# A change to a kernel

A Trainium2 kernel in raw Bass. Each change is traced through the code before it is run; then its result is given, and at the end why.

## The inputs

From the reference program:

~~~python
D_MODEL = 1024
BATCH = 1
SEQ = 256
DEPTH = 1
ATT_HEAD_DIM = 128
ATT_HEADS = 8
ATT_WIDTH = ATT_HEADS * ATT_HEAD_DIM
MOBA_BLOCK = 256
MOBA_TOPK = 3
MOBA_QCHUNK = 64
REL_BUCKETS = 32
REL_MAX_DIST = 2048
MLSTM_HEADS = 4
MLSTM_WIDTH = D_MODEL
MLSTM_HEAD_DIM = MLSTM_WIDTH // MLSTM_HEADS
MLSTM_CHUNK = 64
QKV_BLOCK = 4
CONV_WIDTH = 4
MIX_WIDTH = ATT_WIDTH + MLSTM_WIDTH
IN_COLS = 4 * ATT_WIDTH + 2 * MLSTM_WIDTH
RMS_EPS = 1e-6
LN_EPS = 1e-5
_first_inputs = first_inputs
_narrow_inputs = first_inputs
CHUNK = 64
Q_BLOCK = 128
HEAD_DIM = 64
N_DIFF_HEADS = 4
N_SB_HEADS = 8
DIFF_WIDTH = N_DIFF_HEADS * 2 * HEAD_DIM
SB_WIDTH = N_SB_HEADS * HEAD_DIM
MIX_WIDTH_2 = DIFF_WIDTH + SB_WIDTH
IN_WIDTH = 3 * MIX_WIDTH_2
D_FF = 4 * D_MODEL
ROPE_THETA = 10000.0
NORM_EPS = 1e-6
N_MOD = 6
DEPTH_3 = 2
MEM_LEN = 256
MEM_HEADS = 4
MEM_WIDTH = MEM_HEADS * HEAD_DIM
MIX_WIDTH_3 = D_MODEL
CONV_CH = MIX_WIDTH_3 - MEM_WIDTH
CONV_WIDTH_3 = 31
SWA_Q_HEADS = 12
WINDOW = 128
def setup_inputs(seed=0):
    out = dict(first_inputs(seed))
    for name, value in second_inputs(seed + 1).items():
        if name != "x":
            out[name + "_2"] = value
    for name, value in third_inputs(seed + 2).items():
        if name != "x":
            out[name + "_3"] = value
    return out
def setup_inputs(seed=0):
    import zlib
    import numpy as np
    out = dict(_drawn_inputs(seed))
    spreads = {}
    factors = {'mix_norm_g_2': 6.391,
     'lambda_q1_2': 3.499,
     'lambda_k1_2': 3.386,
     'lambda_k2_2': 3.326,
     'diff_subln_g_2': 3.196,
     'ffn_norm_g_2': 3.861,
     'mem_norm_g_3': 2.861,
     'mem_k_norm_g_3': 4.863,
     'cv_memq_norm_g_3': 5.591,
     'sw_k_norm_g_3': 2.979,
     'sw_memq_norm_g_3': 6.935}
    for name, (base, spread) in spreads.items():
        noise = np.random.default_rng([zlib.crc32(name.encode()), seed]).standard_normal(out[name].shape)
        drawn = base * np.exp(spread * noise) if base else spread * noise
        out[name] = jnp.asarray(drawn.astype(out[name].dtype))
    for name, factor in factors.items():
        out[name] = (out[name] * factor).astype(out[name].dtype)
    return out
~~~

## The kernel

This version passes the check below. Parts that the changes do not touch are left out, as marked.

~~~python
from contextlib import ExitStack
import numpy as np
import concourse.bass as bass
from concourse import mybir
F32 = mybir.dt.float32
F32R = mybir.dt.float32r
I32 = mybir.dt.int32
ALU = mybir.AluOpType
ACT = mybir.ActivationFunctionType
AX = mybir.AxisListType.X
P = 128
S = 256
NT = S // P
D = 1024
# ... lines 15 to 20 left out
CONV, CONVW = 768, 31
CC = CONV // P
# ... lines 23 to 31 left out
RING = 7
PIECE = 2048
# ... lines 34 to 49 left out
SPLIT_SLOTS = 3
# ... lines 51 to 109 left out
    at, out, n = {}, [], 0
    parts = {k: parts[k] for k in EARLY + tuple(k for k in parts if k not in EARLY)}
    for k, a in parts.items():
        at[k] = (n, n + a.shape[1])
# ... lines 114 to 118 left out
        self.name, self.sem, self.val, self.base = name, sem, val, base
# ... lines 120 to 139 left out
    def sig(self, name, *key, by=1):
        self.n[name] = self.n.get(name, 0) + by
        self.seen[(name,) + key] = self.n[name]
        return Signal(name, self.sem(name), self.value(name, self.n[name]), self.n[name])
    def at(self, name, *key):
        v = self.known.seen[(name,) + key] if self.known else 1
        return self.sem(name), self.value(name, v)
# ... lines 147 to 173 left out
    def free(self, *key):
        n = self.number(*key)
        name = f"drained{n % 4}"
        self.c.n[name] = max(self.c.n.get(name, 0), n // 4 + 1)
        return Signal(name, self.c.sem(name), self.c.value(name, n // 4 + 1), n // 4 + 1)
    def emptied(self, *key):
        n = self.number(*key)
        name = f"drained{n % 4}"
        return self.c.sem(name), self.c.value(name, n // 4 + 1)
class Stream:
# ... lines 184 to 186 left out
    def free(self, key, signal):
        n = self.number[key]
        self.freed[n] = (signal.name, signal.base)
    def half_free(self, hp, signal):
        self.halves[hp] = (signal.name, signal.base)
    def half_wait(self, hp, ahead=0):
# ... lines 193 to 205 left out
    def place(self, key):
        return self.known.landing[key][0] if self.known else 0
# ... lines 208 to 211 left out
    def ready(self, key):
        s, v = self.known.landing[key] if self.known else (0, 16)
        return self.c.sem(f"landed{s}"), v
def program(nc, A, out, const_at, known=None, upto=9):
    c = Count(known[0] if known else None)
    J = Jobs(c, known[1] if known else None)
    W = Stream(c, known[2] if known else None)
    ctx = ExitStack()
    with ctx:
# ... lines 221 to 224 left out
        def sb(name, *shape, dt=F32):
            return ctx.enter_context(nc.sbuf_tensor(name, [P, *shape], dt))
# ... lines 227 to 232 left out
        ident, ones = C("ident"), C("ones")
        with ExitStack() as phase:
            ring_r = phase.enter_context(nc.sbuf_tensor("ring_r", [P, RING, PIECE], F32R))
        ring = sb("ring", RING, PIECE)
        xres = sb("xres", NT, D)
        with ExitStack() as phase:
            nrm_r = phase.enter_context(nc.sbuf_tensor("nrm_r", [P, NT, D], F32R))
        nrm = sb("nrm", NT, D)
        wide = sb("wide", D)
        vcol = sb("vcol", 4, P)
        st = sb("st", 64)
# ... lines 244 to 268 left out
        with ExitStack() as phase:
            def sa(name, *shape):
                return phase.enter_context(nc.sbuf_tensor(name, [P, *shape], F32))
# ... lines 272 to 276 left out
            junk = sa("junk", D)
        with ExitStack() as phase:
            def sp_(name, *shape, dt=F32R):
                return phase.enter_context(nc.sbuf_tensor(name, [P, *shape], dt))
            rows_hi_last = sp_("rows_hi_last", 2, D)
            mix1_lo = sp_("mix1_lo", 16, S)
            d_lo = sp_("d_lo", SPLIT_SLOTS, PIECE // 2)
            rows_hi_odd = sp_("rows_hi_odd", D)
            sp_("units_10_and_11", 2 * 1024, dt=F32)
            mix1_hi = sp_("mix1_hi", 8, S)
            sp_("units_14_and_15", 2 * 1024, dt=F32)
            d_hi = sp_("d_hi", SPLIT_SLOTS, PIECE // 2)
            dT_lo = sp_("dT_lo", KC, S)
            sp_("over_probT", 2, 512, dt=F32)
            dT_hi = sp_("dT_hi", KC, S)
        with ExitStack() as phase:
            def se(name, *shape, dt=F32):
                return phase.enter_context(nc.sbuf_tensor(name, [P, *shape], dt))
            w_hi, w_lo = se("w_hi", SPLITS, PIECE // 2, dt=F32R), se("w_lo", SPLITS, PIECE // 2, dt=F32R)
            with ExitStack() as inner:
                def sf(name, *shape, dt=F32R):
                    return inner.enter_context(nc.sbuf_tensor(name, [P, *shape], dt))
                sf("units_12_to_15", 4 * 1024, dt=F32)
                hT_hi, hT_lo = sf("hT_hi", KC, S), sf("hT_lo", KC, S)
                f_hi, f_lo = sf("f_hi", 4, 512), sf("f_lo", 4, 512)
        with ExitStack() as phase:
            def sm(name, *shape, dt=F32R):
                return phase.enter_context(nc.sbuf_tensor(name, [P, *shape], dt))
# ... lines 305 to 307 left out
            ey_hi, ey_lo, ey = sm("ey_hi", D), sm("ey_lo", D), sm("ey", D, dt=F32)
# ... lines 309 to 312 left out
        acc = [ctx.enter_context(nc.psum_tensor(f"sum{i}", [P, 512], F32)) for i in range(4)]
        hparts = [junk[:, 0:512], nrm[:, 0, 0:512], junk[:, 512:1024], nrm[:, 0, 512:1024]]
        relrow = nc.dram_tensor("relrow", (P, HEADS1, 511), F32, kind="Internal").ap()
        hrows = nc.dram_tensor("hrows", (S + P, D), F32, kind="Internal").ap()
        xrows = nc.dram_tensor("xrows", (S + P, D), F32, kind="Internal").ap()
# ... lines 318 to 325 left out
        mix1_hi = [mix1_hi[:, h, :] for h in range(8)] + [nrm_r[:, j, q * S:(q + 1) * S] for q in range(4) for j in range(2)]
        even, odd = (d_hi[:, 0, :], d_hi[:, 1, :]), (d_hi[:, 2, :], rows_hi_odd[:, :])
# ... lines 328 to 330 left out
        qT, kT, vt = U(12, 8, S), U(0, 8, S), U(10, NT, D)
        xmT, xcT, vm = U(12, 8, S), U(2, 8, S), U(10, NT, D)
# ... lines 333 to 339 left out
        gm, gf = U(15, D), U(14, D)
# ... lines 341 to 344 left out
        def tile(stage):
            return dlogit if stage in ("d", "dd") else logit
        memkT, memv = U(15, 2, S), U(15, NT, 256, off=512)
        memx, memT = U(12, NT, D), U(12, KC, S)
        uT, cT = U(0, CC, S), U(2, CC, S)
# ... lines 350 to 355 stand in the diff
        ffa = {"ff": U(15, 2, 512), "dn": U(12, 2, 512)}
        hsq = U(7, 2, 512)
        rsw = U(11, 2, 512)
        swq, swk = U(0, 6, S), U(2, 2, S)
        swv = U(3, NT, 256)
# ... lines 361 to 398 left out
        def _(sp):
# ... lines 400 to 404 left out
            def piece(key, *loads):
# ... lines 406 to 409 left out
                if base[0] is not None:
# ... lines 411 to 413 left out
                    if i < 0:
                        name, v = W.known.freed[n - RING] if W.known else ("piece_used", 1)
                        sp.wait_ge(c.sem(name), v)
                elif n >= RING:
                    name, v = W.known.freed[n - RING] if W.known else ("piece_used", 1)
                    sp.wait_ge(c.sem(name), c.value(name, v))
                for dst, src in loads:
                    sp.dma_start(dst(ring[:, s, :]), src).then_inc(c.sem(f"landed{s}"), 16)
                    W.slot[s] += 16
                W.landing[key] = (s, W.slot[s])
            def shaped(a, b, lo=0, hi=None):
                return lambda slot: slot[:, 0:a * b].rearrange("p (a b) -> p a b", a=a)[:, :, lo:b if hi is None else hi]
# ... lines 426 to 432 left out
            def chunk_rows(name, w, k):
                piece((name, k), (shaped(2, D), w.rearrange("(k p) n -> p k n", p=P)[:, 2 * k:2 * k + 2, :]))
# ... lines 435 to 524 left out
        def _(pe):
# ... lines 526 to 543 left out
            def free(keys, signal):
                for k in keys:
                    W.free(k, signal)
# ... lines 547 to 594 left out
            def in_half(hp):
# ... lines 596 to 601 left out
                pe.wait_ge(*c.at("d_lo", hp))
                hi, lo = (w[:, hp % SPLIT_SLOTS, :].rearrange("p (k n) -> p k n", k=2) for w in (d_hi, d_lo))
# ... lines 604 to 625 left out
            def sum_rows(stage, name, n, mixT, ready=lambda k: None, ks=None, first=0, last_=None):
                last_ = n - 1 if last_ is None else last_
                for k in ks or range(n):
                    w = landed((name, k)).rearrange("p (k n) -> p k n", k=2)
                    ready(k)
                    for t in range(NT):
                        for h in range(2):
                            for j in range(2):
                                last = mm(acc[2 * t + h][:, :], mixT[:, 2 * k + j, t * P:(t + 1) * P],
                                          w[:, j, h * 512:(h + 1) * 512], start=(k == first and j == 0), stop=(k == last_ and j == 1))
                            if k == last_ and t + h < 2:
                                last.then_inc(c.sig("sums", stage, 2 * t + h).sem, 1)
                    s = c.sig("piece_used", stage, k)
                    last.then_inc(s.sem, 1)
                    free([(name, k)], s)
# ... lines 641 to 806 left out
            def b1_out(k):
                first, last_ = k == B1_ORDER_OUT[0], k == B1_ORDER_OUT[-1]
                lo = ring_r[:, W.place(("w_out", k)), :].rearrange("p (k n) -> p k n", k=2)
                for t in range(NT):
                    for h in range(2):
                        for j in range(2):
# ... lines 813 to 815 left out
                            m_hi, m_lo = (x[:, t * P:(t + 1) * P] for x in (mix1_hi[2 * k + j], mix1_lo[:, 2 * k + j, :]))
                            hi, cs = rows_hi[k][j], slice(h * 512, (h + 1) * 512)
# ... lines 818 to 820 left out
                        if last_ and t + h < 2:
                            last.then_inc(c.sig("sums", "b1", 2 * t + h).sem, 1)
# ... lines 823 to 949 left out
            def ffn(stage):
                def split(hp):
                    pe.wait_ge(*c.at("ff_lo", stage, hp))
                    return w_hi[:, hp % SPLITS, :], w_lo[:, hp % SPLITS, :]
# ... lines 954 to 959 left out
                for p, (name, g) in enumerate(FFN[stage]):
# ... lines 961 to 965 left out
                    if rows:
                        if g == n - 1:
                            for x in range(2 * NT):
                                t, h = x // 2, x % 2
                                for half in range(2):
                                    hi, lo = split(2 * p + half)
# ... lines 972 to 977 left out
                                if x < 3:
                                    last.then_inc(c.sig("sums", stage, x).sem, 1)
                            continue
                        for half in range(2):
                            hp = 2 * p + half
                            hi, lo = split(hp)
# ... lines 984 to 990 left out
                    else:
                        for half in range(2):
                            hp = 2 * p + half
                            hi, lo = split(hp)
                            hi, lo = (w.rearrange("p (k n) -> p k n", k=4) for w in (hi, lo))
# ... lines 996 to 1031 left out
            turn_x("cv")
# ... lines 1033 to 1055 left out
            cols_T("cvp", "cv_in", 2 * CONV, 256, fresh="cv")
            cols_T("cvp", "cv_in", CONV, 256)
            head_rms("cvq2", 1)
            cols_T("cvp", "cv_in", 0, 256)
# ... lines 1060 to 1064 left out
            cols_T("cvp", "cv_in", CONV + 256, 256)
# ... lines 1066 to 1069 left out
            cols_T("cvp", "cv_in", 256, 256)
# ... lines 1071 to 1073 left out
            cols_T("cvp", "cv_in", CONV + 512, 256)
            cm_out(1)
            cols_T("cvp", "cv_in", 512, 256)
            pe.wait_ge(*J.emptied("cvp", 2))
            for n, (k, d) in enumerate(CONV_TAPS):
                pe.wait_ge(*c.at("tap_ready", n))
                mm(acc[k - 4][:, d:S], diag[:, n % DIAGS, :], uT[:, k, 0:S - d], start=(d == 0), stop=(d == CONVW - 1))\
                    .then_inc(c.sig("tap_used", n).sem, 1)
            b = J.fill(pe, "cmean")
            for k in range(CC):
                pe.wait_ge(*c.at("cmean_in", k))
                last = mm(ps[b][:, 0:S], ones, cT[:, k, :], start=(k == 0), stop=(k == CC - 1))
# ... lines 1086 to 1088 left out
            w = landed(("cv_out", 3)).rearrange("p (k n) -> p k n", k=2)
            for t in range(NT):
                for j in range(2):
                    for h in range(2):
                        last = mm(acc[2 * t + h][:, :], mix3[:, 6 + j, t * P:(t + 1) * P], w[:, j, h * 512:(h + 1) * 512],
                                  start=(j == 0), stop=False)
                if t == 0:
                    b = J.fill(pe, "cvar")
                    for k in range(CC):
                        pe.wait_ge(*c.at("cvar_in", k))
                        var = mm(ps[b][:, 0:S], ones, sq3[:, k, :], start=(k == 0), stop=(k == CC - 1))
                    done(var, "cvar")
# ... lines 1101 to 1107 stand in the diff
            if upto < 4:
                return
            turn_x("sw", (2, 5))
            def sw_project(g, q, fresh=None):
                w = []
                for h in range(2):
# ... lines 1114 to 1274 left out
            with pe.Fori(0, n_rounds) as r:
                c.enter(r)
                def split(hp):
                    pe.wait_ge(*(c.before if hp < AHEAD else c.at)("lo_ready", hp))
                    return x_hi[:, hp % MSLOTS, :], x_lo[:, hp % MSLOTS, :]
# ... lines 1280 to 1285 left out
                def widen(key, weight, g):
                    b = J.fill(pe, key, g)
                    for q in range(4):
                        hp = 2 * ROUND_PIECES.index((weight, g, q // 2)) + q % 2
                        hi, lo = split(hp)
# ... lines 1291 to 1304 left out
                def narrow(g):
                    pe.wait_ge(*J.emptied("xt", g))
                    for k in range(4 * g, 4 * g + 4):
                        hp = 2 * ROUND_PIECES.index(("xdown", k // 2)) + k % 2
                        hi, lo = split(hp)
# ... lines 1310 to 1355 left out
            for h in range(2):
                pe.wait_ge(*c.at("ey_low_end", h))
                for t in range(NT):
                    scatter(t, h, (acc[2 + h], ps[h])[t]).then_inc(c.sig("scattered_end", h, t).sem, 1)
            c.loop = None
        @block.scalar
        def _(act):
            def do(ins, s=None):
                s = s or c.sig("act_step")
                ins.then_inc(s.sem, 1)
                act.wait_ge(s.sem, s.val)
            def go(ins, s):
                ins.then_inc(s.sem, 1)
# ... lines 1369 to 1430 left out
            act.dma_start(wide[:, :], everywhere(A["g_post"], D)).then_inc(c.sem("wide_in"), 16)
# ... lines 1432 to 1460 left out
            def rows_high(k):
                key, n = ("w_out", k), B1_ORDER_OUT.index(k)
                act.wait_ge(*W.ready(key))
                if n == len(B1_ORDER_OUT) - 1:
                    act.wait_ge(*J.full("b1S", HEADS1 - 1))
                elif n >= 2:
                    act.wait_ge(*c.at("piece_used", "b1", B1_ORDER_OUT[n - 2]))
# ... lines 1468 to 1483 left out
            def roots(stage, *ts):
                s0 = 4 * NORMS.index(stage)
                for t in ts:
                    ss, r = st[:, s0 + t:s0 + t + 1], st[:, s0 + 2 + t:s0 + 3 + t]
                    for h in range(2):
                        act.wait_ge(*c.at("x_part", stage, 2 * t + h))
                        do(f(junk[:, 512:1024], xres[:, t, h * 512:(h + 1) * 512], ACT.Square, accum_out=ss))
                        if h == 0:
                            do(f(r, ss, ACT.Identity, scale=1.0 / D, bias=C("eps")[:, 0:1]))
                        else:
                            do(f(r, ss, ACT.Sqrt, scale=1.0 / D, bias=r), c.sig("root", stage, t))
            def gains(stage, gain):
                for q in (1, 3):
                    act.wait_ge(*J.full(stage, q))
                    for j in range(2):
                        k = 2 * q + j
                        do(f(hT[:, k, :], ps[J.bank(stage, q)][:, j * S:(j + 1) * S], ACT.Copy, scale=gain(k)), J.free(stage, q) if j else None)
            def high_gains(stage, gain, shift=None, hi=hT_hi):
                def take(q):
                    act.wait_ge(*J.full(stage, q))
                    for j in range(2):
                        k, x = 2 * q + j, hparts[q][:, j * S:(j + 1) * S]
                        b = ps[J.bank(stage, q)][:, j * S:(j + 1) * S]
                        do(f(x, b, ACT.Identity, scale=gain(k), bias=shift(k)) if shift else f(x, b, ACT.Copy, scale=gain(k)),
                           J.free(stage, q) if j else None)
                def high_part(q):
                    act.wait_ge(*J.emptied(stage, q))
                    do(f(pair(hi, q), hparts[q], ACT.Copy), c.sig("h_high", stage, q))
# ... lines 1512 to 1518 left out
            def split_high(upto):
                for hp in range(split_at[0], upto):
                    key = SPLIT_KEYS[hp // 2]
                    if hp % 2 == 0:
                        act.wait_ge(*W.ready(key))
                    if hp >= SPLIT_SLOTS:
                        act.wait_ge(*W.split_used(hp - SPLIT_SLOTS))
                    lo = (hp % 2) * (PIECE // 2)
                    go(f(d_hi[:, hp % SPLIT_SLOTS, :], ring[:, W.place(key), lo:lo + PIECE // 2], ACT.Copy), c.sig("d_hi", hp))
                split_at[0] = upto
            act.wait_ge(*c.at("piece_used", "b1", B1_ORDER_OUT[-2]))
            split_high(SPLIT_SLOTS)
            do(f(st[:, 62:63], st[:, 63:64], ACT.Sqrt))
            for x in range(2 * NT):
                act.wait_ge(*(c.at("piece_used", "b1", B1_ORDER_OUT[-1]) if x == 3 else c.at("sums", "b1", x)))
                ss, r = st[:, 4 + x:5 + x], st[:, 40 + x // 2:41 + x // 2]
                do(f(logit[:, x, :], acc[x][:, :], ACT.Square, accum_out=ss))
                if x % 2:
                    do(f(r, ss, ACT.Sqrt, scale=1.0 / D, bias=r), c.sig("root", "post1", x // 2))
                else:
                    do(f(r, ss, ACT.Identity, scale=1.0 / D, bias=C("eps")[:, 0:1]))
# ... lines 1540 to 1542 left out
            high_gains("mix2", lambda k: modc[:, 8 + k:9 + k], lambda k: modc[:, k:k + 1], dT_hi)
            def take_wide(g, *dsts):
                for q, dst in enumerate(dsts):
                    act.wait_ge(*c.at("wide_done", g, q))
                    do(f(dst, acc[2 * (g % 2) + q][:, :], ACT.Copy), c.sig("wide_free", g, q))
            def both(x):
                return x.rearrange("p a b -> p (a b)")
            def softplus(i):
# ... lines 1551 to 1555 left out
                do(f(x, x, ACT.Ln, bias=ones[:, 0:1]), c.sig("softplus", i))
# ... lines 1557 to 1561 left out
            def stick_take(i):
                for h in (2 * i, 2 * i + 1):
                    m = 64 * (h % 2)
                    copy(mix2[m:m + 64, 4 + h // 2, :], ("sbo", h), S, rows=slice(m, m + 64))
            def diff_exps(h):
                exps("d", 2 * h, T384, 2 * h % 6)
# ... lines 1568 to 1573 stand in the diff
                    act.preload_act_table_set("natural_log_exp_and_others")
                    act.wait_ge(*c.at("lambda_dots"))
                    do(f(lam[:, 0:2], lam[:, 0:2], ACT.Exp), c.sig("lambda_exp"))
                if hp == 7:
                    take_wide(1, pair(skT, 0), pair(skT, 1))
                if hp == 9:
# ... lines 1580 to 1597 left out
                if hp == 19:
                    stick_take(2)
                    stick_exp(3)
                    take_wide(4, kraw[:, 0, :], kraw[:, 1, :])
                if hp == 21:
                    stick_take(3)
# ... lines 1604 to 1610 stand in the diff
            probs_T("dd", 1, T384, "ddO")
            diff_exps(3)
            probs_T("dd", 2, T384, "ddO")
            probs_T("dd", 3, T384, "ddO")
            act.wait_ge(*J.full("ddO", NDIFF - 1))
            def high_parts(stage):
                at_ = [0]
                def high(upto):
                    for hp in range(at_[0], min(upto, 2 * len(FFN[stage]))):
                        key = W.ffn_key(stage, hp // 2)
                        if hp % 2 == 0:
                            act.wait_ge(*W.ready(key))
# ... lines 1623 to 1625 left out
                        go(f(w_hi[:, hp % SPLITS, :], ring[:, W.place(key), lo:lo + PIECE // 2], ACT.Copy), c.sig("ff_hi", stage, hp))
# ... lines 1627 to 1637 left out
            do(f(st[:, 62:63], st[:, 63:64], ACT.Sqrt))
# ... lines 1639 to 1644 left out
            roots("cv", 0, 1)
            copy(pair(memkT, 0), ("memk", 0))
            copy(memv[:, :, :].rearrange("p a b -> p (a b)"), ("memv",))
            gains("cv", lambda k: vec("cv_attn_norm_g_3", k))
# ... lines 1649 to 1654 left out
            def memory(stage):
                for i in range(MEMH + 3):
# ... lines 1657 to 1660 left out
                    if i >= 3:
                        m, h = 64 * ((i - 3) % 2), i - 3
                        copy(mix3[m:m + 64, 6 + h // 2, :], (stage + "O", h), S, rows=slice(m, m + 64))
            def taps(first, end):
                for n in range(first, end):
# ... lines 1666 to 1668 left out
                    col = vec("cv_dw_w_3", CC * (CONVW - 1 - d) + k)
                    go(f(diag[:, n % DIAGS, :], ident, ACT.Copy, scale=col), c.sig("tap_ready", n))
            taps(0, DIAGS)
            copy(pair(mqT, 0), ("cvp", 6))
            head_rms("cvq2", [pair(mqT, 0)], 1)
            def gate(g):
                key = ("cvp", 3 + g)
                act.wait_ge(*J.full(*key))
                for j in range(2):
                    do(f(sg3[:, g, j * S:(j + 1) * S], ps[J.bank(*key)][:, j * S:(j + 1) * S], ACT.Sigmoid,
                         bias=vec("cv_b_glu_3", CC + 2 * g + j)), J.free(*key) if j else None)
# ... lines 1680 to 1684 left out
            copy(probT[:, 1, :], ("cmT", 1))
            cm_exps(2)
            cm_exps(3)
            copy(mix3[:, 6, :], ("cmO", 0), S)
            copy(probT[:, 0, :], ("cmT", 2))
# ... lines 1690 to 1702 stand in the diff
                do(f(mix3[:, k, :], cT[:, k, :], ACT.Silu, scale=vec("cv_ln_g_3", k), bias=vec("cv_ln_b_3", k)),
                   c.sig("conv_act", k))
            high = high_parts("dn")
            high(SPLITS)
            do(f(st[:, 62:63], st[:, 63:64], ACT.Sqrt))
            roots("cvf", 0, 1)
            for q in range(KC // 2):
                act.wait_ge(*J.full("cvf", q))
                for j in range(2):
                    k = 2 * q + j
                    do(f(hT_hi[:, k, :], ps[J.bank("cvf", q)][:, j * S:(j + 1) * S], ACT.Copy, scale=vec("cv_ffn_norm_g_3", k)),
                       c.sig("h_high", "cvf", q) if j else None)
            ffn("dn", high, "gate", ACT.Silu)
            if upto < 4:
                return
            def sw_take(key, n, *parts):
# ... lines 1719 to 1723 left out
                for i, (dst, lo, cols, gain) in enumerate(parts):
                    do(f(dst, x[:, lo:lo + cols], ACT.Copy, scale=vec(gain)), J.free(*key) if i == len(parts) - 1 else None)
# ... lines 1726 to 1728 left out
            do(f(st[:, 62:63], st[:, 63:64], ACT.Sqrt))
# ... lines 1730 to 1740 left out
            for i in range(SW_PAIRS + SM_PAIRS + 2):
                if i < SW_PAIRS + SM_PAIRS:
# ... lines 1743 to 1757 left out
                    else:
                        do(f(m[:, 12:13], m[:, 12:13], ACT.Copy), c.sig("pair_exp", i))
# ... lines 1760 to 1767 left out
            for hp in range(AHEAD):
                if hp % 2 == 0:
                    act.wait_ge(*W.ready(ROUND_PIECES[hp // 2]))
                s, lo = W.place(ROUND_PIECES[hp // 2]), (hp % 2) * (PIECE // 2)
                go(f(x_hi[:, hp, :], ring[:, s, lo:lo + PIECE // 2], ACT.Copy), c.sig("hi_ready", "first", hp))
            do(f(aT[:, 510:511], ones[:, 0:1], ACT.Sqrt))
            roots("moe", 0, 1)
            gains("moe", lambda k: vec("sw_ffn_norm_g_3", k))
            copy(aT[0:NEXP, 0:S], ("router",), S, rows=slice(0, NEXP))
            do(f(aT[:, 510:511], ones[:, 0:1], ACT.Exp))
# ... lines 1778 to 1785 left out
            with act.Fori(0, n_rounds) as r:
# ... lines 1787 to 1809 left out
                act.wait_ge(*c.before("piece_used", "xdown", FFE // P - 1))
# ... lines 1811 to 1832 left out
            for h in range(2):
                act.wait_ge(*(c.at("piece_used", "xdown", FFE // P - 1) if h else c.at("half_summed")))
# ... lines 1835 to 1839 left out
        def _(dve):
            v = nc.vector
            def do(ins, s=None):
                s = s or c.sig("vec_step")
                ins.then_inc(s.sem, 1)
                dve.wait_ge(s.sem, s.val)
# ... lines 1846 to 1878 left out
                    do(v.tensor_scalar(x, b[:, 0:n], scale, None, ALU.mult), J.free(stage + "S", i))
                else:
                    do(v.scalar_tensor_tensor(x, b[:, 0:n], scale, bias, ALU.mult, ALU.add), J.free(stage + "S", i))
# ... lines 1882 to 1902 left out
            def add_sums(stage, into, last, gate=None):
                def add(t, h):
                    dve.wait_ge(*(c.at(*last) if t + h == 2 else c.at("sums", stage, 2 * t + h)))
# ... lines 1906 to 1916 left out
            def scale_x(stage, t, h):
                r = st[:, 4 * NORMS.index(stage) + 2 + t:4 * NORMS.index(stage) + 3 + t]
                cs = slice(h * 512, (h + 1) * 512)
# ... lines 1920 to 1950 left out
            def split(hi, lo, x, s):
                do(v.tensor_copy(hi, x))
                do(v.tensor_tensor(lo, x, hi.bitcast(F32), ALU.subtract), s)
            def low_parts(stage):
                at_ = [0]
                def low(upto):
                    for hp in range(at_[0], min(upto, 2 * len(FFN[stage]))):
# ... lines 1958 to 1960 left out
                        v.tensor_tensor(w_lo[:, hp % SPLITS, :], ring[:, W.place(key), lo:lo + PIECE // 2],
                                        w_hi[:, hp % SPLITS, :].bitcast(F32), ALU.subtract).then_inc(s.sem, 1)
# ... lines 1963 to 1990 left out
            def ada_sum(*places):
                for x in places:
                    if x >= 4:
                        dve.wait_ge(*J.full("ada", ADA[x - 4]))
                    for h in range(2):
                        key, y = ("ada", 512 * ADA[x], h), adasum[x % 4]
                        dve.wait_ge(*W.ready(key))
# ... lines 1998 to 2045 left out
            go = c.sig("gates_in")
# ... lines 2047 to 2111 left out
            def rows_low(k):
                for j in range(2):
                    dve.wait_ge(*c.at("rows_high", k, j))
                    x, cs = W.place(("w_out", k)), slice(j * D, (j + 1) * D)
# ... lines 2116 to 2147 left out
            def split_low(upto):
                for hp in range(split_at[0], upto):
                    key = SPLIT_KEYS[hp // 2]
                    dve.wait_ge(*c.at("d_hi", hp))
                    lo, s = (hp % 2) * (PIECE // 2), c.sig("d_lo", hp)
                    v.tensor_tensor(d_lo[:, hp % SPLIT_SLOTS, :], ring[:, W.place(key), lo:lo + PIECE // 2],
                                    d_hi[:, hp % SPLIT_SLOTS, :].bitcast(F32), ALU.subtract).then_inc(s.sem, 1)
                    if hp % 2:
                        W.free(key, s)
                split_at[0] = upto
            split_low(SPLIT_SLOTS)
            def post1(t, h):
                if h == 0:
                    dve.wait_ge(*c.at("root", "post1", t))
                    do(v.reciprocal(st[:, 40 + t:41 + t], st[:, 40 + t:41 + t]))
                cs = slice(h * 512, (h + 1) * 512)
                do(v.scalar_tensor_tensor(nrm[:, t, cs], acc[2 * t + h][:, :], st[:, 40 + t:41 + t], wide[:, cs], ALU.mult, ALU.mult))
                do(v.tensor_tensor(xres[:, t, cs], xres[:, t, cs], nrm[:, t, cs], ALU.add), c.sig("x_part", "mix2", 2 * t + h))
# ... lines 2166 to 2173 left out
            split_gains("mix2", lambda k: modc[:, 8 + k:9 + k], lambda k: modc[:, k:k + 1], dT_hi, dT_lo)
# ... lines 2175 to 2185 left out
            def stick_logs(i):
                z, sp_, lb = sz[i % 3], sx[i % 3], sl[i % 3]
                dve.wait_ge(*c.at("softplus", i))
                do(v.scalar_tensor_tensor(lb, z, 0.0, sp_, ALU.min, ALU.subtract))
                do(v.tensor_tensor(z, lb, z, ALU.subtract))
# ... lines 2191 to 2211 left out
            def diff_take(x):
# ... lines 2213 to 2218 left out
                do(v.tensor_reduce(st[:, 44 + 4 * x:48 + 4 * x], junk[:, 0:512].rearrange("p (a b) -> p a b", b=P), AX, ALU.add),
                   c.sig("squares_v", "subln", x))
            def subln_scale(x):
                dve.wait_ge(*c.at("rstd", "subln", x))
                for t in range(NT):
                    y = nrm[:, t, 2 * x * P:(2 * x + 2) * P].rearrange("p (a b) -> p a b", b=P)
                    do(v.tensor_tensor(y, y, spread(st[:, 52 + 4 * x + 2 * t:54 + 4 * x + 2 * t], P), ALU.mult),
                       c.sig("normed", "subln", x) if t else None)
            def subln_gain(x):
                b = bank("subln", x)
                for j in range(2):
                    do(v.tensor_scalar(mix2[:, 2 * x + j, :], b[:, j * S:(j + 1) * S], vec("diff_subln_g_2"), 1.0 - LAMBDA_INIT,
# ... lines 2231 to 2236 stand in the diff
                    do(v.tensor_scalar(lam[:, 2:3], lam[:, 0:1], lam[:, 1:2], LAMBDA_INIT, ALU.subtract, ALU.add))
                    do(v.tensor_scalar(lam[:, 2:3], lam[:, 2:3], -1.0, None, ALU.mult))
                if hp == 9:
                    stick_logits(1)
                if hp == 10:
# ... lines 2242 to 2268 left out
                if hp == 21:
                    rope(2)
                    rope(3)
                if hp == 22:
                    dve.wait_ge(*J.full("sbo", NSB - 1))
# ... lines 2274 to 2280 stand in the diff
            diff_probs(2)
            diff_logits(3)
            diff_take(0)
            diff_probs(3)
            subln_scale(0)
# ... lines 2286 to 2293 left out
            norm_x("ffn2", add_sums("b2", "ffn2", ("piece_used", "b2", OUT2[-1]), gm), late=True)
# ... lines 2295 to 2308 left out
            def final2(t, h):
                x, r = xres[:, t, h * 512:(h + 1) * 512], st[:, 4 * NORMS.index("final2") + 2 + t:4 * NORMS.index("final2") + 3 + t]
                do(v.scalar_tensor_tensor(x, x, r, wide[:, h * 512:(h + 1) * 512], ALU.mult, ALU.mult), c.sig("x_part", "cv", 2 * t + h))
# ... lines 2312 to 2321 left out
            invert("cv", 0)
            scale_x("cv", 0, 0)
            final2(1, 1)
            scale_x("cv", 0, 1)
            invert("cv", 1)
            scale_x("cv", 1, 0)
            scale_x("cv", 1, 1)
            if upto < 3:
                return
            gains("cv", lambda k: vec("cv_attn_norm_g_3", k), every=2)
            head_normed("memk2", [pair(memkT, 0)], [vec("mem_k_norm_g_3")])
            def glu(g):
                b = bank("cvp", g)
                dve.wait_ge(*J.emptied("cvp", 3 + g))
                for j in range(2):
                    do(v.scalar_tensor_tensor(uT[:, 2 * g + j, :], b[:, j * S:(j + 1) * S], vec("cv_b_glu_3", 2 * g + j),
                                              sg3[:, g, j * S:(j + 1) * S], ALU.add, ALU.mult), J.free("cvp", g) if j else None)
            def conv_first(k):
                v.tensor_scalar(cT[:, k, :], uT[:, k, :], vec("cv_dw_w_3", CC * (CONVW - 1) + k), vec("cv_dw_b_3", k), ALU.mult, ALU.add)\
                    .then_inc(c.sig("conv_step", k, 0).sem, 1)
            def conv_tap(k, y, d, after):
                dve.wait_ge(*c.at("conv_step", *after))
                s = c.sig("conv_step", k, d)
                v.scalar_tensor_tensor(y[:, d:S], uT[:, k, 0:S - d], vec("cv_dw_w_3", CC * (CONVW - 1 - d) + k), y[:, d:S],
# ... lines 2346 to 2353 left out
            def conv_ready(ks):
                for k in ks:
                    dve.wait_ge(*c.at("conv_step", k, CONVW - 1))
                    do(v.tensor_copy(xtr[:, 6, k:k + 1], ones[:, 0:1]), c.sig("cmean_in", k))
# ... lines 2358 to 2385 left out
            conv_ready((2, 3))
            def memory(stage, between=lambda i: None):
                for i in range(MEMH + 1):
                    if i < MEMH:
                        logits(stage, i, T512, i % 4, H64 ** -0.5, None)
# ... lines 2391 to 2406 stand in the diff
            for q in range(KC // 2):
                dve.wait_ge(*c.at("h_high", "cvf", q))
                for j in range(2):
                    k = 2 * q + j
                    s = c.sig("h_split", "cvf", k)
                    v.scalar_tensor_tensor(hT_lo[:, k, :], ps[J.bank("cvf", q)][:, j * S:(j + 1) * S], vec("cv_ffn_norm_g_3", k),
                                           hT_hi[:, k, :].bitcast(F32), ALU.mult, ALU.subtract).then_inc(s.sem, 1)
                do(v.tensor_copy(xtr[:, 6, 4:5], ones[:, 0:1]), J.free("cvf", q))
# ... lines 2415 to 2433 left out
            for g in range(2):
# ... lines 2435 to 2437 left out
                do(v.tensor_copy(xtr[:, 6, g:g + 1], ones[:, 0:1]), c.sig("sw_ready", g))
            rms_invert(2)
            for i in range(SW_PAIRS + SM_PAIRS + 3):
                if i < SW_PAIRS:
# ... lines 2442 to 2444 left out
                    for j in range(2):
# ... lines 2446 to 2451 left out
                        do(v.tensor_scalar(m[:, 8 + 2 * j:10 + 2 * j], m[:, 2 * j:2 * j + 2], fsink[:, h:h + 1], None, ALU.subtract), c.sig("pair_max", h))
# ... lines 2453 to 2458 left out
                if i == 2:
                    rms_apply(2, 0, (pair(mqT, 0), 0, 512))
                    do(v.tensor_copy(xtr[:, 6, 2:3], ones[:, 0:1]), c.sig("sw_ready", 2))
# ... lines 2462 to 2471 left out
                if i == SW_PAIRS + SM_PAIRS + 1:
                    for hp in range(AHEAD):
                        dve.wait_ge(*c.at("hi_ready", "first", hp))
                        s, lo = W.place(ROUND_PIECES[hp // 2]), (hp % 2) * (PIECE // 2)
                        v.tensor_tensor(x_lo[:, hp, :], ring[:, s, lo:lo + PIECE // 2],
                                        x_hi[:, hp, :].bitcast(F32), ALU.subtract).then_inc(c.sig("lo_ready", "first", hp).sem, 1)
                if i >= 3:
                    do(v.tensor_copy(mix3[:, i - 3, :], bank("aO", i - 3)[:, 0:S]), J.free("aO", i - 3))
# ... lines 2480 to 2555 left out
            with dve.Fori(0, n_rounds) as r:
                c.enter(r)
                at_, next_ = [AHEAD], [0]
                def low(upto, at_=at_):
                    for hp in range(at_[0], upto):
                        dve.wait_ge(*c.at("hi_ready", hp))
                        s, lo = W.place(ROUND_PIECES[hp // 2]), (hp % 2) * (PIECE // 2)
                        v.tensor_tensor(x_lo[:, hp % MSLOTS, :], ring[:, s, lo:lo + PIECE // 2],
                                        x_hi[:, hp % MSLOTS, :].bitcast(F32), ALU.subtract).then_inc(c.sig("lo_ready", hp).sem, 1)
# ... lines 2565 to 2595 left out
            for h in range(2):
                dve.wait_ge(*c.at("ey_high_end", h))
                cs = slice(h * 512, (h + 1) * 512)
# ... lines 2599 to 2608 left out
        def _(pool):
            g = nc.gpsimd
            def do(ins, s=None):
                s = s or c.sig("pool_step")
                ins.then_inc(s.sem, 1)
                pool.wait_ge(s.sem, s.val)
# ... lines 2615 to 2624 left out
            pool.dma_start(gm, everywhere(A["ada_b_2"][:, 2 * D:3 * D], D)).then_inc(c.sem("gates_bias_in"), 16)
# ... lines 2626 to 2630 left out
            pool.dma_start(gf, everywhere(A["ada_b_2"][:, 5 * D:6 * D], D)).then_inc(c.sem("gates_bias_in"), 16)
# ... lines 2632 to 2634 left out
            pool.dma_start(wide[:, :], everywhere(A["final_norm_g_2"], D)).then_inc(c.sem("final_gain_in"), 16)
# ... lines 2636 to 2647 left out
            pool.dma_start(wide[:, :], everywhere(A["sw_ffn_norm_g_3"], D)).then_inc(c.sem("moe_gain_in"), 16)
# ... lines 2649 to 2689 left out
def build(core, inputs, upto=9):
# ... lines 2691 to 2708 left out
~~~

## The check

Each version is built for the chip and then run in the instruction-level simulator with its race detector on. The run must end, and the outputs must be finite and agree with the reference within bounds. A version can fail by a data race, a semaphore race, a deadlock, NaN or inf, wrong values, a read of memory that it has not written, or a refusal by the build. The simulator fills memory that was never written with NaN and refuses most reads of bytes that still belong to an earlier tile.

## Change 1, to the kernel above

~~~diff
--- before.py
+++ after.py
@@ -350,6 +350,9 @@
         mqT, mq2 = U(4, 2, S), U(4, 512, off=512)
         sg3 = U(8, 4, 512)
         lnw = U(10, 2, S)
+        cv_hi = {0: (d_hi[:, 0, :], d_hi[:, 1, :]), 1: (d_hi[:, 2, :], rows_hi_odd[:, :]), 2: (d_lo[:, 1, :], d_lo[:, 2, :])}
+        mix3_hi = [mix1_lo[:, k, :] for k in range(CC)]
+        mix3_lo = [mix1_lo[:, 12 + k, :] if k < 4 else d_lo[:, 0, (k - 4) * S:(k - 3) * S] for k in range(CC)]
         sq3 = U(5, CC, S)
         mix3 = U(13, 8, S)
         diag = U(12, DIAGS, P)
@@ -1101,7 +1104,24 @@
             s = c.sig("piece_used", "cv", 3)
             last.then_inc(s.sem, 1)
             free([("cv_out", 3)], s)
-            sum_rows("cv", "cv_out", 4, mix3, lambda k: pe.wait_ge(*c.at("conv_act", 2 * k + 1)), (0, 1, 2), 3, 2)
+            for k in range(3):
+                lo = ring_r[:, W.place(("cv_out", k)), :].rearrange("p (k n) -> p k n", k=2)
+                for t in range(NT):
+                    for h in range(2):
+                        for j in range(2):
+                            if t + h == 0:
+                                pe.wait_ge(*c.at("cv_low", k, j))
+                                pe.wait_ge(*c.at("conv_split", 2 * k + j))
+                            m_hi, m_lo = (x[2 * k + j][:, t * P:(t + 1) * P] for x in (mix3_hi, mix3_lo))
+                            hi, cs = cv_hi[k][j], slice(h * 512, (h + 1) * 512)
+                            mm(acc[2 * t + h][:, :], m_hi, hi[:, cs], start=False, stop=False)
+                            mm(acc[2 * t + h][:, :], m_hi, lo[:, j, cs], start=False, stop=False)
+                            last = mm(acc[2 * t + h][:, :], m_lo, hi[:, cs], start=False, stop=(k == 2 and j == 1))
+                        if k == 2 and t + h < 2:
+                            last.then_inc(c.sig("sums", "cv", 2 * t + h).sem, 1)
+                s = c.sig("piece_used", "cv", k)
+                last.then_inc(s.sem, 1)
+                free([("cv_out", k)], s)
             turn_x("cvf", (2, 5))
             keep_busy(2)
             ffn("dn")
@@ -1568,6 +1588,7 @@
                 exps("d", 2 * h + 1, T384, (2 * h + 1) % 6)
             n_halves = 2 * len(SPLIT_KEYS)
             for hp in range(n_halves):
+                split_high(min(hp + 1 + SPLIT_SLOTS, n_halves))
                 if hp == 3:
                     take_wide(0, pair(sqT, 0), pair(sqT, 1))
                 if hp == 5:
@@ -1604,7 +1625,6 @@
                 if hp == 23:
                     diff_exps(0)
                     take_wide(5, vd[:, 0, :], vd[:, 1, :])
-                split_high(min(hp + 1 + SPLIT_SLOTS, n_halves))
             diff_exps(1)
             diff_exps(2)
             probs_T("dd", 0, T384, "ddO")
@@ -1690,13 +1710,21 @@
             copy(probT[:, 1, :], ("cmT", 3))
             gate(2)
             copy(mix3[:, 7, :], ("cmO", 1), S)
+            def cv_high(k):
+                act.wait_ge(*W.ready(("cv_out", k)))
+                for j in range(2):
+                    go(f(cv_hi[k][j], ring[:, W.place(("cv_out", k)), j * D:(j + 1) * D], ACT.Copy), c.sig("cv_high", k, j))
             taps(DIAGS, len(CONV_TAPS))
+            act.wait_ge(*J.emptied("cvp", 2))
+            cv_high(0)
+            cv_high(1)
             for k in range(CC):
                 act.wait_ge(*c.at("centred", k))
                 do(f(sq3[:, k, :], cT[:, k, :], ACT.Square), c.sig("cvar_in", k))
+            cv_high(2)
             act.wait_ge(*J.full("cvar"))
             do(f(lnw[:, 1, :], ps[J.bank("cvar")][:, 0:S], ACT.Sqrt, scale=1.0 / CONV, bias=C("eps")[:, 1:2]), J.free("cvar"))
-            do(f(sg3[:, 3, 0:1], ones[:, 0:1], ACT.Silu))
+            do(f(st[:, 62:63], ones[:, 0:1], ACT.Silu))
             flat = lambda v: v.rearrange("p a b -> p (a b)")
             for k in range(CC):
                 act.wait_ge(*c.at("conv_normed", k))
@@ -2231,6 +2259,7 @@
                                        ALU.mult, ALU.mult), J.free("subln", x) if j else None)
             n_halves = 2 * len(SPLIT_KEYS)
             for hp in range(n_halves):
+                split_low(min(hp + 1 + SPLIT_SLOTS, n_halves))
                 if hp == 8:
                     stick_logits(0)
                     dve.wait_ge(*c.at("lambda_exp"))
@@ -2274,7 +2303,6 @@
                     diff_logits(0)
                 if hp == 23:
                     diff_logits(1)
-                split_low(min(hp + 1 + SPLIT_SLOTS, n_halves))
             diff_probs(0)
             diff_logits(2)
             diff_probs(1)
@@ -2391,16 +2419,28 @@
                     between(i)
                     if i >= 1:
                         probs(stage, i - 1, T512, (i - 1) % 4)
+            def cv_low(k):
+                for j in range(2):
+                    dve.wait_ge(*c.at("cv_high", k, j))
+                    x, cs = W.place(("cv_out", k)), slice(j * D, (j + 1) * D)
+                    v.tensor_tensor(ring_r[:, x, cs], ring[:, x, cs], cv_hi[k][j].bitcast(F32), ALU.subtract)\
+                        .then_inc(c.sig("cv_low", k, j).sem, 1)
+            cv_low(0)
+            cv_low(1)
             for k in CONV_PE:
                 dve.wait_ge(*c.at("tap_used", (k - 3) * CONVW - 1))
                 do(v.tensor_scalar(cT[:, k, :], acc[k - 4][:, 0:S], vec("cv_dw_b_3", k), None, ALU.add), c.sig("cmean_in", k))
             do(v.tensor_scalar(lnw[:, 0, :], bank("cmean")[:, 0:S], 1.0 / CONV, None, ALU.mult), J.free("cmean"))
             for k in range(CC):
                 v.tensor_tensor(cT[:, k, :], cT[:, k, :], lnw[:, 0, :], ALU.subtract).then_inc(c.sig("centred", k).sem, 1)
+            cv_low(2)
             dve.wait_ge(*J.emptied("cvar"))
             do(v.reciprocal(lnw[:, 1, :], lnw[:, 1, :]))
             for k in range(CC):
                 v.tensor_tensor(cT[:, k, :], cT[:, k, :], lnw[:, 1, :], ALU.mult).then_inc(c.sig("conv_normed", k).sem, 1)
+            for k in range(CC):
+                dve.wait_ge(*c.at("conv_act", k))
+                split(mix3_hi[k], mix3_lo[k], mix3[:, k, :], c.sig("conv_split", k))
             low = low_parts("dn")
             low(SPLITS)
             norm_x("cvf", add_sums("cv", "cvf", ("piece_used", "cv", 2)), late=True)
~~~

### Trace

**Step 1. The diff, hunk by hunk.**
- Views: `cv_hi` (d_hi slots 0, 1, 2, `rows_hi_odd`, d_lo slots 1, 2), `mix3_hi` (mix1_lo 0 to 5), `mix3_lo` (mix1_lo 12 to 15, then d_lo slot 0).
- PE: `sum_rows("cv", ...)` becomes a three-product split loop into acc[0..3], waiting on `cv_low` and `conv_split`, signalling `sums` and `piece_used`.
- ACT: `split_high` moves from the end to the top of each `hp` trip.
- ACT: `cv_high(0..2)` is added behind `J.emptied("cvp", 2)`; the Silu dummy moves from `sg3[:, 3, 0:1]` to `st[:, 62:63]`.
- DVE: `split_low` moves to the top of the trip.
- DVE: `cv_low(0..2)` is added, and six `split(...)` calls just before `low_parts("dn")`.

**Step 2. Where the views lie.** A unit is 1024 fp32 columns. The split phase allocates rows_hi_last (2 units: 0, 1), mix1_lo (16*256 = 4096: units 2 to 5), d_lo (3*1024: 6, 7, 8), rows_hi_odd (9), then `units_10_and_11`. That filler's name confirms the origin at unit 0. mix1_hi takes 12 and 13, then `units_14_and_15`, and d_hi takes 16, 17, 18.
So mix3_hi[0..5] is units 2 to 3.5, exactly `cT = U(2, CC, S)`. mix3_lo[0..3] is unit 5 and mix3_lo[4..5] the first half of unit 6, exactly `sq3 = U(5, CC, S)`. cv_hi[2] is units 7 and 8; cv_hi[1][1] is unit 9.

**Step 3. Does the split overwrite live cT or sq3?** For k = 0, DVE waits `conv_act` 0, which ACT's Silu raises on finishing its read of cT[0]. It then writes mix3_hi[0] over those bytes. k = 5 is the same. sq3's last reader is the `cvar` matmul; DVE passed `J.emptied("cvar")`, raised by ACT's Sqrt after `J.full("cvar")`. Both closed. Inside `split`, the `do` wait orders hi before lo.

**Step 4. Does cv_high overwrite sg3?** `sg3 = U(8, 4, 512)` covers units 8 and 9; g = 2 is the first half of unit 9, under rows_hi_odd. ACT waits `J.emptied("cvp", 2)`, raised by DVE's `glu(2)` through `J.free("cvp", g)` when its read of sg3[2] ends. cv_high(2) writes unit 8 (g = 0, 1) later still, and the glus are in order on DVE. The old dummy at sg3[:, 3, 0:1] would have hit column 512 of unit 9, hence its move; `st[:, 62:63]` already serves as ACT's scratch. Closed.

**Step 5. Ring pieces and PSUM flags.** `cv_high(k)` waits `W.ready`; `cv_low(k)` waits `cv_high` per j, then rewrites its half elementwise in place; PE waits `cv_low`. The slot is freed by PE's `piece_used`. In acc, `cv_out` 3 opened the group with `start=(j == 0)`, and all new matmuls use start=False, so they accumulate; stop comes at k = 2, j = 1. `sums` is raised for t + h < 2: (0,0), (0,1) and (1,0) give t + h of 0, 1, 1, so three signals, 0, 1, 2, as in `sum_rows`. DVE's bias read of acc[0] and acc[1] precedes `cmean_in`, on which PE waits before the `cv_out` 3 matmuls. Operands are F32R on both sides. Sound.

**Step 6. The moved splits.** At hp = 0, ACT now waits `split_used(0)` and writes half 3 into slot 0 before other work of the trip; at hp = 3 it waits `split_used(3)` before `take_wide(0)`; at the last trips `min` caps at n_halves. DVE's `split_low` then waits `d_hi` of that half, which ACT issued without needing DVE's same-trip work. Could PE need trip-hp work from ACT before half hp is finished? The PE interleaving is left out, so this stays open and carries no finding.

**Step 7. What follows the new reads in the same bytes?** The FFN phase overlays the units again: w_hi, w_lo, then `units_12_to_15`. That name forces 2*SPLITS = 12, so SPLITS = 6: w_hi is units 0 to 5 and w_lo is units 6 to 11. hT_hi is 16, 17 and hT_lo is 18, 19.
Behind the conv_act loop ACT runs `high = high_parts("dn")`, `high(SPLITS)`, for hp = 0 to 5:
- hp 2: w_hi[2] = unit 2, over mix3_hi[0..3].
- hp 3: w_hi[3] = unit 3, over mix3_hi[4..5].
- hp 5: w_hi[5] = unit 5, over mix3_lo[0..3].

Before the change this was harmless: cT was read last by ACT's own Silu, sq3 was finished, and PE read only `mix3 = U(13, 8, S)`. Now PE reads units 2, 3 and 5 through `cv_out` k = 0, 1, 2.

**Step 8. Does some wait hold ACT back?** The printed wait is `W.ready(key)` on even hp. The keys for hp 0 to 5 are dn pieces 0, 1, 2. With RING = 7, these and the four cv_out pieces fit together, so if the pieces follow each other in the stream, a dn piece needs only an earlier cv_in slot freed, not a cv_out one. Lines 1623 to 1625 are left out. They must at least define `lo`, and the sibling `split_high` spends its place there on a slot-reuse wait under `if hp >= SPLIT_SLOTS`, which with `SPLITS` in that place would not fire for hp < 6. Nothing printed ties hp 2 to `conv_split` or to `piece_used "cv"`. ACT's last shared event is its own `conv_act` 5, while DVE may still be doing split(5), writing unit 3, and PE has at best begun k = 0.

**Step 9. The DVE side.** After the sixth split, DVE runs `low(SPLITS)`: w_lo[0] = unit 6 (mix3_lo[4..5]), w_lo[1] = unit 7 and w_lo[2] = unit 8 (cv_hi[2]), w_lo[3] = unit 9 (cv_hi[1][1]). These need `ff_hi`, which comes from ACT. DVE's wait on `("piece_used", "cv", 2)` sits in `add_sums`, after `low(SPLITS)`. PE cannot start its k = 2, j = 1 products before `conv_split` 5, raised immediately before `low(SPLITS)` begins. The write of unit 6 and PE's read of mix3_lo[5] are therefore unordered by the printed lines. The Trainium skill's overview says engines run in parallel and are ordered by semaphores alone.

**Step 10. d_hi under hT.** cv_hi[0] and cv_hi[1][0] (units 16 to 18) lie under hT_hi and hT_lo. Those writes wait `J.full("cvf", q)` or `h_high`, raised after PE's turn_x, which follows the split loop in PE order; the Trainium skill's TensorE page says matmuls complete in program order. This one is ordered.

**Step 11. Weighing.** The step 6 hazard is only possible. The overlap of w_hi and w_lo with mix3_hi, mix3_lo and cv_hi follows from the layout, with no ordering in the printed lines on either engine. Overwritten operands would also spoil values, but the race detector should meet the unordered accesses first. Forecast: a data race as `high(SPLITS)` or `low(SPLITS)` of "dn" writes bytes PE still reads for `cv_out`.

Verdict before the run: it fails with a data race (chance of passing: 7 in 100).

### Result

The version failed with a data race.

~~~text
RaceCondition: Single-core race (core 0)
WRITE(w_hi) without proper synchronization with prior op READ(mix1_lo) which is DVE instruction #912, but this WRITE is only synchronized with DVE instructions through #910.
Prior Instruction I-11902 : DVE TensorTensor wait:S[vec_step]>=376 out=[dt.float32r@mix1_lo_set+3072:[[4096, 128], [1, 256]]] in=[dt.float32@arena_set+13312:[[16384, 128], [1, 256]], dt.float32@mix1_lo_set:[[4096, 128], [1, 256]]] op=AluOpType.subtract  update:S[conv_split]++1
Current Instruction I-8780 : ACT Activation wait:S[landed6]>=272 out=[dt.float32r@w_hi_set+2048:[[6144, 128], [1, 1024]]] in=[dt.float32@ring_set+12288:[[14336, 128], [1, 1024]], 0, 1, 0] func=ActivationFunctionType.Copy  update:S[ff_hi]++1
~~~

## Trying a fix

Steps 7 and 8 found this: ACT's w_hi+2048 is slot 2 of `high(SPLITS)`, over `mix3_hi[0]`, which DVE #912 still reads; ACT reaches only #910. The repair can hold ACT until PE's last `cv_out` product, which also covers step 9's `w_lo` writes through `ff_hi`.

~~~diff
--- before.py
+++ after.py
@@ -1732,4 +1732,5 @@
                    c.sig("conv_act", k))
             high = high_parts("dn")
+            act.wait_ge(*c.at("piece_used", "cv", 2))
             high(SPLITS)
             do(f(st[:, 62:63], st[:, 63:64], ACT.Sqrt))
~~~

PE raises the awaited count after all its `cv_out` products, and it passed `conv_split` 5 before the last ones, so DVE's splits are covered too. `low(SPLITS)` follows through `ff_hi`. No cycle shows: PE needs only `cv_low` and `conv_split`, which DVE issues before that call, and `conv_act` precedes the wait. The left risk is a second fault in bytes under `cv_hi` or in left-out lines; it looks small. Chance of passing: 87 in 100.

The patched version passed the check.

The run confirms that the `piece_used` wait removes the reported race and shows no second fault; the patched version was not run on a chip. The patch cures the fault and keeps all of change 1. It orders a little more than the fault needs: halves 0, 1 and 4 go to units 0, 1 and 4, which hold no new operand, yet they wait for PE's last `cv_out` product too. That `w_lo` needs no wait of its own follows from DVE's wait on `ff_hi`, which stands in left-out lines (1958 to 1960). The passing run agrees with it, since `low` reads the `w_hi` slot that ACT writes.

## Why change 1 failed

The rule comes from the code and the message: where tensors overlay the same arena bytes, the next writer must be ordered behind the last accesses to the old contents, and between engines that takes a semaphore wait, direct or through a chain. Before the change ACT itself read `cT` last, so its own wait for `conv_act` inside `do` protected the `w_hi` copies there. The change made DVE and PE the last readers.

A chip would be exposed too: the Trainium skill's overview says engines run in parallel, ordered only by semaphores, and PE reads these operands later still.

The trace in hindsight. Step 7 decided it: `hp 2: w_hi[2] = unit 2, over mix3_hi[0..3]` is the reported write.

Step 8 has one false statement: "PE has at best begun k = 0". With splits 0 to 4 done, the waits let PE finish k = 0 and 1 and enter k = 2, j = 0. Its finding leaned on unseen lines before the copy; the message settles them for hp 2, since ACT was not yet ordered behind DVE's split for k = 0.

The reported pair is ACT against DVE's read for k = 0. Steps 8 and 9 named DVE's write for split 5 and PE's reads, the same overlay.

Step 9's second overlap, `w_lo` over `mix3_lo` and `cv_hi`, remains in the patched version but is now ordered through `ff_hi`; no run showed it as a race by itself. Step 6's doubt is settled for the simulator, since the patched version keeps the moved splits.

To carry over. When a change places new operands in bytes that another phase's tensors overlay, list each later writer of those bytes by unit, and find the wait, the explicit drain or the chain of waits that holds it behind the last reads and writes of the new operands. Include early copies such as `high(SPLITS)`, whose only printed wait is for their DMA.
